# A change to a kernel

A Trainium2 kernel in raw Bass. Each change is traced through the code before it is run; then its result is given, and at the end why.

## The inputs

From the reference program:

~~~python
D_MODEL = 1024
BATCH = 1
SEQ = 256
DEPTH = 1
D_MIX = D_MODEL
HEAD_DIM = 64
RET_WIDTH = D_MIX // 2
SB_WIDTH = D_MIX - RET_WIDTH
N_RET_HEADS = RET_WIDTH // HEAD_DIM
N_SB_HEADS = SB_WIDTH // HEAD_DIM
RET_CHUNK = 128
SB_BLOCK = 128
ROPE_BASE = 10000.0
IN_COLS = 4 * RET_WIDTH + 3 * SB_WIDTH
N_KEYS = 128
N_EXPERTS = N_KEYS * N_KEYS
PEER_HEADS = 8
PEER_TOPK = 16
PEER_QDIM = 256
PEER_HALF = PEER_QDIM // 2
PEER_BLOCK = 128
EPS = 1e-6
N_ATTN_HEADS = 8
N_KV_GROUPS = 2
HEADS_PER_GROUP = N_ATTN_HEADS // N_KV_GROUPS
ATTN_WIDTH = N_ATTN_HEADS * HEAD_DIM
CONV_WIDTH = D_MODEL - ATTN_WIDTH
KV_WIDTH = N_KV_GROUPS * HEAD_DIM
N_BRANCH = 3
CMP_BLOCK = 32
CMP_STRIDE = 16
CMP_HIDDEN = 4 * HEAD_DIM
SEL_BLOCK = 64
SEL_TOPK = 16
WINDOW = 512
Q_BLOCK = 128
CONV_K = 3
D_FF = 4 * D_MODEL
IN_WIDTH = ATTN_WIDTH + 6 * KV_WIDTH + N_BRANCH * N_ATTN_HEADS + 3 * CONV_WIDTH
NEG = -1e30
FORCE_BONUS = 1e4
_drawn_inputs = setup_inputs
def setup_inputs(seed=0):
    out = dict(first_inputs(seed))
    for name, value in second_inputs(seed + 1).items():
        if name != "x":
            out[name + "_2"] = value
    return out
def setup_inputs(seed=0):
    import zlib
    import numpy as np
    out = dict(_drawn_inputs(seed))
    spreads = {}
    factors = {'g_mix_norm_2': 3.368,
     'g_q_2': 8.0,
     'g_k_2': 8.0,
     'b_cmp1_2': 8.0,
     'b_cmp2_2': 38.911,
     'g_out_2': 4.856,
     'g_ffn_norm_2': 4.425}
    for name, (base, spread) in spreads.items():
        noise = np.random.default_rng([zlib.crc32(name.encode()), seed]).standard_normal(out[name].shape)
        drawn = base * np.exp(spread * noise) if base else spread * noise
        out[name] = __import__('jax').numpy.asarray(drawn.astype(out[name].dtype))
    for name, factor in factors.items():
        out[name] = (out[name] * factor).astype(out[name].dtype)
    return out
~~~

## The kernel

This version passes the check below. Parts that the changes do not touch are left out, as marked.

~~~python
# ... lines 1 to 3 stand in the diff
from concourse import mybir
ALU = mybir.AluOpType
ACT = mybir.ActivationFunctionType
AX = mybir.AxisListType
F32 = mybir.dt.float32
F32R = mybir.dt.float32r
U32 = mybir.dt.uint32
I32 = mybir.dt.int32
P = 128
NB = 2
T = NB * P
D = 1024
KC = D // P
HD = 64
NH = 8
HW = NH * HD
CHUNK = 512
SLOT = KC * CHUNK
PARTS = 4
PART = SLOT // PARTS
RING = 2
EPS = 1e-6
PH = 8
PK = 16
NKEY = 128
# ... lines 29 to 38 stand in the diff
NPAIR = CMPW // 2
CF = 256
NG = 2
R = NH // NG
# ... lines 43 to 53 left out
CONST = {}
def constants():
    i = np.arange(P)
    parts = {
        "ident": np.eye(P),
        "ones": np.ones((P, P)),
        "after": i[:, None] > i[None, :],
        "before": i[:, None] < i[None, :],
    }
# ... lines 63 to 73 left out
    half = HD // 2
    parts["freq"] = np.tile(np.float32(10000.0) ** (-np.arange(half, dtype=np.float32) / np.float32(half)), (P, 1))
    parts["iota"] = np.tile(np.arange(NKEY), (P, 1))
    at, out = 0, []
# ... lines 78 to 94 left out
ADA_FIRST = 4
# ... lines 96 to 99 left out
GROUPS = CHUNK // P
M_SHIFT, M_SCALE, M_SHIFT2, M_SCALE2 = 0, KC, 3 * KC, 4 * KC
# ... lines 102 to 109 stand in the diff
    + [x for j in range(1, 8) for x in (("up", j, "act"), ("down", j - 1, None))] + [("down", 7, None)]
)
NTH = {(k, j): n for n, (k, j, _) in enumerate(STREAM)}
def emptied():
    found, count, place = {}, {"act": 0, "dve": 0}, 0
    for n, (_, _, who) in enumerate(STREAM):
        if who:
            count[who] += 1
            found[n] = (place, who, count[who])
            place += 1
    return found
# ... lines 121 to 128 stand in the diff
    def __init__(self, eng, sem):
        self.eng, self.sem, self.n = eng, sem, 0
    def __call__(self, ins):
        self.n += 1
        ins.then_inc(self.sem, 1)
        self.eng.wait_ge(self.sem, self.n)
# ... lines 135 to 137 left out
def two_blocks(nc, a, out, stop=None):
    ctx = ExitStack()
    with ctx:
        def sb(name, shape, dt=F32):
            return ctx.enter_context(nc.sbuf_tensor(name, shape, dt))
        def sem(name):
            return ctx.enter_context(nc.semaphore(name))
# ... lines 145 to 157 left out
        wring = sb("wring", [P, RING, SLOT])
        w_hi = sb("w_hi", [P, PARTS, PART], F32R)
        w_lo = sb("w_lo", [P, PARTS, PART], F32R)
# ... lines 161 to 164 left out
        posf = sb("posf", [P, NB])
        st = sb("st", [P, 10, 16])
# ... lines 167 to 176 stand in the diff
        kcn = sb("kcn", [64, 2, HD])
        kcq = sb("kcq", [64, HD])
# ... lines 179 to 181 left out
        with ExitStack() as peer_only:
            a_hi = peer_only.enter_context(nc.sbuf_tensor("a_hi", [P, 4, T], F32R))
            a_lo = peer_only.enter_context(nc.sbuf_tensor("a_lo", [P, 4, T], F32R))
            peer_arena = peer_only.enter_context(nc.sbuf_tensor("peer_arena", [P, 14336], F32))
        arena = sb("arena", [P, 16384])
        ps = ctx.enter_context(nc.psum_tensor("ps", [P, 8, 512], F32))
        psf = ps[:, :, :].rearrange("p b n -> p (b n)")
        def con(name, *dims):
            lo, hi = CONST[name]
            v = const[:, lo:hi]
            return v
        ident, ones = con("ident"), con("ones")
        PAGES = [pages[:, k * D:(k + 1) * D] for k in range(4)]
# ... lines 195 to 210 left out
        def every_other(v, par):
            return v.rearrange("p (h u d) -> p u h d", u=2, d=HD)[:, par, :, :]
# ... lines 213 to 229 stand in the diff
        topf = spare[:, 0:512].rearrange("p (b h k n) -> p b h k n", b=NB, h=PH, k=2)
        bestf = spare[:, 512:1024].rearrange("p (b k h n) -> p b k h n", b=NB, k=2, h=PH)
# ... lines 232 to 237 stand in the diff
        kT2 = arena[:, o + 1024:o + 2048].rearrange("p (r g t) -> p r g t", r=2, g=NG)
# ... lines 239 to 257 left out
        pcT = spare[:, 1024:1536].rearrange("p (b g t) -> p b g t", b=NB, g=NG)
# ... lines 259 to 266 stand in the diff
        w_in_slot = [sem(f"w_in_slot{k}") for k in range(RING)]
# ... lines 268 to 287 stand in the diff
        def pair(kind, j):
            return 2 * (EMPTIED[NTH[kind, j]][0] % 2)
        def ada_rows(j):
            return a["ada_w"][:, j * CHUNK:(j + 1) * CHUNK].rearrange("(k p) n -> p k n", p=P)
        def ada_landed(eng, j):
            first = j < ADA_FIRST
# ... lines 294 to 303 left out
        def stands(eng, kind, j):
            n = NTH[kind, j]
            if kind in RAW:
                eng.wait_ge(w_used, RAW_BEFORE[n + 1])
            else:
                eng.wait_ge(parts_used, SPLIT_BEFORE[n + 1])
# ... lines 310 to 323 stand in the diff
            part = raw[:, u * PART:(u + 1) * PART]
            return part.rearrange("p (k n) -> p k n", n=CHUNK)[:, :, 0:cols]
        def split_part(kind, v, u, cols=CHUNK):
            if kind in ("wq", "up"):
                return v[:, u, :].rearrange("p (k n) -> p k n", n=P)
            return v[:, u, :].rearrange("p (k n) -> p k n", n=CHUNK)[:, :, 0:cols]
        def bank_set(i):
            return 4 - 4 * (i % 2)
        def column(v, first):
            return lambda k: v[:, first + k:first + k + 1]
        def gain(which):
# ... lines 335 to 362 stand in the diff
            sp.dma_start(adab[:, :], a["ada_b"]).then_inc(ld_c, 16)
            sp.dma_start(adab_rows[:, :], a["ada_b_rows"]).then_inc(ld_c, 16)
            hi = CONST["ones"][1]
            sp.dma_start(const[:, 0:hi], a["const"][:, 0:hi]).then_inc(ld_ident, 16)
            sp.dma_start(x_tok[:, :, :], a["x"].rearrange("(b p) n -> p b n", p=P)).then_inc(ld_x, 16)
            def weights(n):
                kind, j, _ = STREAM[n]
                slot = wring[:, n % RING, :]
                if n >= RING:
                    slot_left(sp, n - RING)
# ... lines 373 to 378 stand in the diff
                elif kind == "down":
                    src = a["w_down"][cols, :].rearrange("(f p) n -> p f n", p=P)
                    dst = slot.rearrange("p (f n) -> p f n", n=D)
                else:
# ... lines 383 to 385 left out
                    src = w[:, j * CHUNK:last].rearrange("(k p) n -> p k n", p=P)
                    dst = slot.rearrange("p (k n) -> p k n", k=KC)[:, :, 0:last - j * CHUNK]
# ... lines 388 to 402 left out
            sp.dma_start(peT[:, :, :], a["pe"]).then_inc(ld_cmp, 16)
            sp.dma_start(cbias[:, :, :], a["b_cmp1"]).then_inc(ld_cmp, 16)
            sp.dma_start(w2[:, :, :, :], a["w_cmp2"].rearrange("v (f p) d -> p v f d", p=P)).then_inc(ld_cmp, 16)
            sp.dma_start(b2[:, :, :], a["b_cmp2"]).then_inc(ld_cmp, 16)
            for n in range(RING, NTH["wq", RING]):
# ... lines 408 to 436 stand in the diff
            sp.wait_ge(S["late_free"], 1)
            sp.dma_start(late[:, 0:3 * HW], a["conv_w"].partition_broadcast(P)).then_inc(ld_late, 16)
# ... lines 439 to 445 left out
        def _(pe):
# ... lines 447 to 449 left out
            def free_banks(n):
                place = EMPTIED[n][0]
                if place >= 2:
                    who, count = BY_PLACE[place - 2]
                    pe.wait_ge(emptied_by[who], count)
                return 2 * (place % 2)
# ... lines 456 to 471 left out
            def ada_gate2(j, bank):
                pe.wait_ge(S["ada_summed"], summed(j))
# ... lines 474 to 483 stand in the diff
                    k = 2 * u + kk
# ... lines 485 to 491 left out
            def column_part(bank, u):
                hi, lo = (v[:, u, :].rearrange("p (k n) -> p k n", n=P) for v in (w_hi, w_lo))
                o = psf[:, bank * 512 + u * T:bank * 512 + (u + 1) * T]
                for k in range(KC):
                    pe.matmul(o, hi[:, k, :], hT_hi[:, k, :], start=(k == 0), stop=False)
                    pe.matmul(o, hi[:, k, :], hT_lo[:, k, :], start=False, stop=False)
                    mm = pe.matmul(o, lo[:, k, :], hT_hi[:, k, :], start=False, stop=(k == KC - 1))
                mm.then_inc(parts_used, 1)
            def row_part(u, first, last):
                hi, lo = (v[:, u, :].rearrange("p (s n) -> p s n", n=512) for v in (w_hi, w_lo))
                for b in range(NB):
                    t = slice(b * P, (b + 1) * P)
                    for half in range(2):
                        o = ps[:, 4 + 2 * b + half, :]
                        pe.matmul(o, a_hi[:, u, t], hi[:, half, :], start=first, stop=False, skip_group_check=True)
                        pe.matmul(o, a_hi[:, u, t], lo[:, half, :], start=False, stop=False, skip_group_check=True)
                        mm = pe.matmul(o, a_lo[:, u, t], hi[:, half, :], start=False, stop=last, skip_group_check=True)
                mm.then_inc(parts_used, 1)
# ... lines 510 to 641 left out
            for j in range(1, 4):
# ... lines 643 to 647 left out
                    pe.wait_ge(S["gate_out"], 2)
# ... lines 649 to 687 stand in the diff
            pe.wait_ge(S["kv_ready"], 1)
# ... lines 689 to 806 left out
        def _(act):
# ... lines 808 to 855 left out
            def empty(kind, j, dst, src, func=ACT.Copy, bias=0.0):
                stands(act, kind, j)
                act.activation(dst, src, func, bias=bias).then_inc(emptied_by["act"], 1)
# ... lines 859 to 916 left out
            def take_scores(j):
                bank = 4 + 2 * (j % 2)
                act.wait_ge(S["sub_done"], j + 1)
                act.copy(score[:, :, 2 * j:2 * j + 2, :].rearrange("p b h n -> p b (h n)"), ps[:, bank:bank + 2, :])\
                    .then_inc(S["sub_out"], 1)
            for j in range(4):
                split(*(("wq", j + 1) if j < 3 else ("dn", 0)))
                b0 = pair("wq", j)
                empty("wq", j, qryT[:, 4 * j:4 * j + 4, :].rearrange("p c t -> p (c t)"),
                      psf[:, b0 * 512:b0 * 512 + 1024])
                if j == 1:
                    act.wait_ge(S["ada_used"], ADA_FIRST + len(ADA))
# ... lines 929 to 994 stand in the diff
                act.activation(ptile[:, b, 0:D], x_tok[:, b, :], ACT.Square, accum_out=st[:, 0, b:b + 1])\
# ... lines 996 to 998 left out
            def take_win2(j):
                b0, n = pair("win2", j), width("win2", j)
# ... lines 1001 to 1092 left out
        def _(pool):
# ... lines 1094 to 1105 left out
            for b in range(NB):
                src = proj[:, b, 0:2 * HW].rearrange("p (h f d) -> p h f d", f=2, d=HD // 2)
                dst = h_tok[:, b, :].rearrange("p (h f d) -> p h f d", f=2, d=HD // 2)
# ... lines 1109 to 1112 left out
                own(pool.tensor_tensor(dst[:, :, 1, :], src[:, :, 1, :], cos, ALU.mult))
                own(pool.tensor_tensor(rot[1], src[:, :, 0, :], sin, ALU.mult))
# ... lines 1115 to 1137 stand in the diff
            pool.wait_ge(emptied_by["act"], emptied_count("win2", 4))
            u = z[:, :, Z_H:Z_H + HW]
# ... lines 1140 to 1156 left out
        def _(dve):
# ... lines 1158 to 1166 left out
            def split(kind, j, acts=None, step=None, parts=range(PARTS)):
                n = NTH[kind, j]
                for u in parts:
                    if acts is not None:
                        act_rest(acts, u, step)
                    dve.wait_ge(split_hi, SPLIT_BEFORE[n] + u + 1)
                    hi, lo = (split_part(kind, v, u, width(kind, j)) for v in (w_hi, w_lo))
                    dve.tensor_tensor(lo, part_of(kind, wring[:, n % RING, :], u, width(kind, j)), hi, ALU.subtract)\
                        .then_inc(split_lo, 1)
# ... lines 1176 to 1336 left out
            def ret_decay(b4):
                dve.wait_ge(S["ret_scores"], b4 + 1)
                for n in range(3):
                    ins = dve.tensor_tensor(tiles[:, b4, n * 512:(n + 1) * 512].rearrange("p (h i) -> p h i", h=4),
# ... lines 1341 to 1376 left out
            for j in range(2):
# ... lines 1378 to 1385 left out
                dve.sem_inc(emptied_by["dve"], 1)
                dve.sem_inc(S["x1_ready"], 1)
            scales(2, NB, D, 6, halves=True)
            split("wq", 0, parts=range(PARTS - 1, PARTS))
            h_round(3, gain=column(modc, M_SCALE2), shift=column(modc, M_SHIFT2))
# ... lines 1391 to 1442 stand in the diff
            for half in range(2):
# ... lines 1444 to 1507 stand in the diff
            stands(dve, "ex", STEPS - 1)
            for b in range(NB):
                own(dve.tensor_tensor(h_tok[:, b, :], psf[:, 1024 * (2 + b):1024 * (3 + b)], GATE2, ALU.mult))
                dve.tensor_tensor(x_tok[:, b, :], x_tok[:, b, :], h_tok[:, b, :], ALU.add).then_inc(S["x2_ready"], 1)
# ... lines 1512 to 1534 left out
            for v in range(2):
                for hi in range(2):
# ... lines 1537 to 1539 left out
                    ins = dve.tensor_tensor(dst, win[:, 0, :, :, hi:hi + NCMP], code, ALU.add)
# ... lines 1541 to 1550 left out
            for r in range(2):
                spread_r = st[:, 9, 4 * r:4 * r + 4].rearrange("p (b g) -> p b g", b=NB)
                own(dve.tensor_tensor(zk[r], zk[r], spread_r.unsqueeze(3).to_broadcast([P, NB, NG, HD]), ALU.mult))
                for b in range(NB):
                    ins = dve.tensor_tensor(kdup[:, b, r, :, :, :],
# ... lines 1556 to 1728 left out
~~~

## The check

Each version is built for the chip and then run in the instruction-level simulator with its race detector on. The run must end, and the outputs must be finite and agree with the reference within bounds. A version can fail by a data race, a semaphore race, a deadlock, NaN or inf, wrong values, a read of memory that it has not written, or a refusal by the build. The simulator fills memory that was never written with NaN and refuses most reads of bytes that still belong to an earlier tile.

## Change 1, to the kernel above

~~~diff
--- before.py
+++ after.py
@@ -1,3 +1,4 @@
+import itertools
 from contextlib import ExitStack
 import numpy as np
 import concourse.bass as bass
@@ -29,10 +30,14 @@
 NE = NKEY * NKEY
 EF = CHUNK // NKEY
 STEPS = NE // CHUNK
-LEAD = 8
 OT = 4
-OB = 4
+OB = 8
 TT = 8
+KEPT = 3
+AHEAD = 4
+TURN_AFTER = 13
+SPREAD_FROM = 15
+SPREAD_LEAD = 2
 NCMP = 15
 CMPW = 32
 CSTEP = 16
@@ -102,8 +107,8 @@
 G_1, G_2, G_MIX, G_OUT, G_FFN = range(5)
 STREAM = (
     [("win", j, "act") for j in WIN] + [("wout", j, "dve") for j in range(2)]
-    + [("wq", j, "act") for j in range(4)] + [("dn", j, "act") for j in range(LEAD)]
-    + [x for j in range(STEPS) for x in ([("dn", j + LEAD, "act")] if j + LEAD < STEPS else []) + [("ex", j, None)]]
+    + [("wq", j, "act") for j in range(4)] + [("dn", j, "act") for j in range(STEPS)]
+    + [("ex", j, None) for j in range(STEPS)]
     + [("win2", j, "act") for j in range(6)] + [("cmp", j, None) for j in range(2)]
     + [("wo", j, "dve") for j in range(2)]
     + [("up", 0, "act")]
@@ -121,8 +126,6 @@
 RAW = ("cmp",)
 SPLIT_BEFORE = [sum(k not in RAW for k, _, _ in STREAM[:n]) * PARTS for n in range(len(STREAM) + 1)]
 RAW_BEFORE = [sum(k in RAW for k, _, _ in STREAM[:n]) for n in range(len(STREAM) + 1)]
-BY_POOL = [NTH["wq", j] for j in range(2, 4)] + [NTH["dn", j] for j in range(LEAD)]
-POOL0, POOL1 = SPLIT_BEFORE[BY_POOL[0]], SPLIT_BEFORE[BY_POOL[-1] + 1]
 EMPTIED = emptied()
 BY_PLACE = {p: (who, c) for p, who, c in EMPTIED.values()}
 class Chain:
@@ -167,10 +170,7 @@
         cbias = sb("cbias", [P, 2, 2])
         w2 = sb("w2", [P, 2, 2, HD])
         b2 = sb("b2", [1, 2, HD])
-        topi = sb("topi", [P, NB, 2, PK], U32)
-        besti1 = sb("besti1", [P, NB, PK], U32)
         besti = sb("besti", [P, NB, 2, PH, PK], U32)
-        cur = sb("cur", [P, 2, 3, OB * OT])
         gatec = sb("gatec", [P, NB, NH, 3])
         mx = sb("mx", [P, 2, NB, R])
         sm = sb("sm", [P, 2, NB, R])
@@ -213,17 +213,16 @@
         h_flat = h_tok[:, :, :].rearrange("p b n -> p (b n)")
         h_full = h_flat.rearrange("p (k t) -> p k t", k=KC)
         qryT = peer_arena[:, 0:16 * T].rearrange("p (c t) -> p c t", c=16)
-        onehot = peer_arena[:, 0:4096].rearrange("p (k s t n) -> p k s t n", k=2, s=OB, t=OT)
+        onehot = peer_arena[:, 0:8192].rearrange("p (s k t n) -> p s k t n", k=2, s=OB, t=OT)
         score = peer_arena[:, 4096:8192].rearrange("p (b h n) -> p b h n", b=NB, h=PH)
         gates_in = peer_arena[:, 4096:8192].rearrange("p (s g f t) -> p s g f t", s=2, g=T // 16, t=16)
         keys = peer_arena[:, 10240:12288].rearrange("p (c n) -> p c n", n=NKEY)
-        acts = [v.rearrange("p (f t) -> p f t", f=EF) for v in
-                [peer_arena[:, 8192 + k * 1024:9216 + k * 1024] for k in range(4)]
-                + PAGES[0:3] + [h_flat[:, 0:1024]]]
+        acts_out = PAGES[0:KEPT]
+        acts_in = [peer_arena[:, 8192 + k * 1024:9216 + k * 1024].rearrange("p (f t) -> p f t", f=EF) for k in range(AHEAD)]
         spread = [v.rearrange("p (n t) -> p n t", t=16) for v in (peer_arena[:, 12288:14336], spare[:, :])]
         pick = peer_arena[:, 0:4096].rearrange("p (b h i j) -> p b h i j", b=NB, h=PH, j=PK)
-        sc2, cand, cand2 = (h_flat[:, k * 512:(k + 1) * 512].rearrange("p (b n) -> p b n", b=NB) for k in range(3))
-        best1 = h_flat[:, 1536:1568].rearrange("p (b n) -> p b n", b=NB)
+        cand, cand2 = (h_flat[:, k * 512:(k + 1) * 512].rearrange("p (b n) -> p b n", b=NB) for k in range(2))
+        topi = h_flat[:, 1024:1536].bitcast(U32).rearrange("p (b h k n) -> p b h k n", b=NB, h=PH, k=2)
         top = h_flat[:, 1568:1632].rearrange("p (b k n) -> p b k n", b=NB, k=2)
         best = h_flat[:, 1632:1888].rearrange("p (b h n) -> p b h n", b=NB, h=PH)
         gsum = h_flat[:, 1888:1904].rearrange("p (b h) -> p b h", b=NB)
@@ -232,6 +231,7 @@
         sel = late[:, 0:768].rearrange("p (b k n) -> p b k n", b=NB, k=3)
         selT = late[:, 768:1536].rearrange("p (k t) -> p k t", k=3)
         gates_dram = nc.dram_tensor("gates_by_expert", (T // 16, P, NKEY * 16), F32, kind="Internal").ap()
+        acts_dram = nc.dram_tensor("acts_by_expert", (STEPS, P, EF * T), F32, kind="Internal").ap()
         z = arena[:, 0:NB * ZW].rearrange("p (b n) -> p b n", b=NB)
         o = NB * ZW
         qT2 = arena[:, o:o + 1024].rearrange("p (c t) -> p c t", c=4)
@@ -259,8 +259,8 @@
         pcs = spare[:, 1536:1792].rearrange("p (c n) -> p c n", n=CSTEP)
         cst = spare[:, 1792:1840].rearrange("p (k c) -> p k c", k=3)
         uT = arena[:, 4096:6144].rearrange("p (s f t) -> p s f t", s=2, f=4)
-        ld_ident, ld_const, ld_x, ld_pos, ld_c, ld_gain, ld_early, ld_keys, ld_gates, ld_late, ld_cmp = (
-            sem(s) for s in ("ld_ident", "ld_const", "ld_x", "ld_pos", "ld_c", "ld_gain", "ld_early", "ld_keys", "ld_gates",
+        ld_ident, ld_const, ld_x, ld_pos, ld_c, ld_gain, ld_early, ld_keys, ld_late, ld_cmp = (
+            sem(s) for s in ("ld_ident", "ld_const", "ld_x", "ld_pos", "ld_c", "ld_gain", "ld_early", "ld_keys",
                              "ld_late", "ld_cmp"))
         ada_in = [sem(f"ada_in{k}") for k in range(ADA_FIRST)]
         ada_later_in = sem("ada_later_in")
@@ -268,20 +268,21 @@
         w_used = sem("w_used")
         split_hi = sem("split_hi")
         split_lo = sem("split_lo")
-        split_lo_pool = sem("split_lo_pool")
         parts_used = sem("parts_used")
         emptied_by = {"act": sem("emptied_by_act"), "dve": sem("emptied_by_dve")}
         dve_own, act_own, pool_own = sem("dve_own"), sem("act_own"), sem("pool_own")
         names = """silu_c h_scaled ada_summed ada_used mod_taken mod_ready gate_out sumsq var std h_ready h_turned h_split tr_done tr_copied_act tr_copied_dve angles trig_ready
         rot_ready ret_scores ret_decayed ret_y ret_y_out ret_gate var_s std_s sbq_ready sb_z sb_exp sb_L sb_ls sb_cum
         sb_logw sb_w sb_y sb_y_out y_ready x1_ready sub_done sub_out
-        tr_hi a_hi_ready a_lo_ready score_max exp_done sel_ready sel_turned cur_ready onehot_raw onehot_ready onehot_used spread_out weighed x2_ready
+        tr_hi a_hi_ready a_lo_ready score_max exp_done sel_ready sel_turned onehot_ready onehot_used spread_out weighed x2_ready
         late_free zrms zstd kv_ready kv_copied blk_ready hdn_out kcmp kvar kstd kcn_ready vcmp_out kct_copied
         s_done s_max p_ready pt_done pt_out o_done o_out cs_done c_max c_exp c_ready c_tr c_out co_done
         u_ready u_shifted conv_out u2_ready x_out stored choose0 choose1""".split()
         S = {n: sem(n) for n in names}
         gates_stored = [sem(f"gates_stored{k}") for k in range(2)]
         gates_landed = [sem(f"gates_landed{k}") for k in range(2)]
+        acts_stored = [sem(f"acts_stored{k}") for k in range(KEPT)]
+        acts_landed = [sem(f"acts_landed{k}") for k in range(AHEAD)]
         block = ctx.enter_context(nc.Block())
         def emptied_count(kind, j):
             return EMPTIED[NTH[kind, j]][2]
@@ -310,14 +311,8 @@
         def slot_left(eng, n):
             if STREAM[n][0] in RAW:
                 eng.wait_ge(w_used, RAW_BEFORE[n + 1])
-            elif n in BY_POOL:
-                eng.wait_ge(split_lo_pool, SPLIT_BEFORE[n + 1] - POOL0)
             else:
-                eng.wait_ge(split_lo, rests(SPLIT_BEFORE[n + 1]))
-        def rests(parts):
-            if isinstance(parts, int) and parts <= POOL0:
-                return parts
-            return parts - (POOL1 - POOL0)
+                eng.wait_ge(split_lo, SPLIT_BEFORE[n + 1])
         def part_of(kind, raw, u, cols=CHUNK):
             if kind in ("wq", "up"):
                 return raw.rearrange("p (k n) -> p k n", n=CHUNK)[:, :, u * P:(u + 1) * P]
@@ -335,28 +330,6 @@
             return lambda k: gains[:, which, k:k + 1]
         def width(kind, j):
             return min(CHUNK, ZW - j * CHUNK) if kind == "win2" else CHUNK
-        down0, down_next, out_next = NTH["dn", 0], NTH["dn", LEAD], EMPTIED[NTH["dn", LEAD]][2]
-        TURNS = (STEPS - LEAD) // LEAD
-        def part0(i):
-            return i * (2 * PARTS) + SPLIT_BEFORE[down_next]
-        def slot_parts(i):
-            if has_down(i):
-                return part0(i), part0(i) + PARTS
-            return None, SPLIT_BEFORE[NTH["ex", i]]
-        def ring_turn(i, up):
-            if not isinstance(i, int):
-                n = down_next + up
-                return n % RING, i * 16 + 16 * (n // RING + 1)
-            n = NTH["ex", i] if up else NTH["dn", i + LEAD]
-            return n % RING, 16 * (n // RING + 1)
-        def expert_steps(fori, body):
-            with fori(0, TURNS) as turn:
-                for k in range(LEAD):
-                    body(turn * LEAD + k, k)
-            for i in range(TURNS * LEAD, STEPS):
-                body(i, i % LEAD)
-        def has_down(i):
-            return not isinstance(i, int) or i + LEAD < STEPS
         @block.sync
         def _(sp):
             sp.dma_start(csilu[:, 0, :], a["c"]).then_inc(ld_c, 16)
@@ -373,6 +346,9 @@
                 cols = slice(j * CHUNK, (j + 1) * CHUNK)
                 if kind == "dn":
                     src, dst = a["peer_down"][j * P:(j + 1) * P, :], slot
+                elif kind == "ex":
+                    src = a["peer_up"][cols, :].rearrange("(f p) n -> p f n", p=P)
+                    dst = slot.rearrange("p (f n) -> p f n", n=D)
                 elif kind == "cmp":
                     src = a["w_cmp1"][j].rearrange("(m p) n -> p m n", p=P)
                     dst = slot.rearrange("p (m n) -> p m n", n=CF)
@@ -408,29 +384,32 @@
                 weights(n)
             sp.wait_ge(S["h_ready"], 4)
             sp.dma_start(keys.rearrange("p c n -> p (c n)"), a["keys"]).then_inc(ld_keys, 16)
-            for n in range(NTH["wq", RING], down_next):
+            def gates_back(turn):
+                sp.dma_start(gates_in[:, turn % 2, :, :, :].rearrange("p g f t -> p g (f t)"),
+                             gates_dram[:, :, turn * 2 * EF * 16:(turn + 1) * 2 * EF * 16].rearrange("g p n -> p g n"))\
+                    .then_inc(gates_landed[turn % 2], 16)
+            def acts_back(j):
+                sp.wait_ge(acts_stored[j % KEPT], 16 * (j // KEPT + 1))
+                sp.dma_start(acts_in[j % AHEAD].rearrange("p f t -> p (f t)"), acts_dram[j])\
+                    .then_inc(acts_landed[j % AHEAD], 16)
+            for n in range(NTH["wq", RING], NTH["dn", STEPS - 3]):
                 weights(n)
-            def expert_slots(i, k):
-                down, up = slot_parts(i)
-                if has_down(i):
-                    par, _ = ring_turn(i, 0)
-                    if isinstance(i, int):
-                        slot_left(sp, NTH["dn", i + LEAD] - RING)
-                    elif k == 0:
-                        slot_left(sp, down_next - RING)
-                        sp.wait_ge(split_lo, rests(down - PARTS))
-                    else:
-                        sp.wait_ge(split_lo, rests(down - PARTS))
-                    sp.dma_start(wring[:, par, :], a["peer_down"][bass.ds(i * P + LEAD * P, P), :])\
-                        .then_inc(w_in_slot[par], 16)
-                par, _ = ring_turn(i, 1)
-                if k == 0 and not isinstance(i, int):
-                    slot_left(sp, down_next + 1 - RING)
-                sp.wait_ge(split_lo, rests(up - PARTS))
-                sp.dma_start(wring[:, par, :].rearrange("p (f n) -> p f n", n=D),
-                             a["peer_up"][bass.ds(i * CHUNK, CHUNK), :].rearrange("(f p) n -> p f n", p=P))\
-                    .then_inc(w_in_slot[par], 16)
-            expert_steps(sp.Fori, expert_slots)
+            for u in range(2):
+                sp.wait_ge(gates_stored[u], 16 * (T // 32))
+            for turn in range(2):
+                gates_back(turn)
+            for j in range(AHEAD):
+                acts_back(j)
+            for n in range(NTH["dn", STEPS - 3], NTH["ex", 2]):
+                weights(n)
+            for j in range(2, STEPS):
+                weights(NTH["ex", j])
+                if j + 2 >= AHEAD and j + 2 < STEPS:
+                    sp.wait_ge(S["a_lo_ready"], (j + 3 - AHEAD) * PARTS)
+                    acts_back(j + 2)
+                    if j % 2 == 0:
+                        sp.wait_ge(S["weighed"], j)
+                        gates_back(j // 2 + 1)
             first_late = NTH["win2", 0]
             for n in range(first_late, first_late + RING):
                 weights(n)
@@ -474,10 +453,7 @@
                 pe.matmul(ps[:, bank, :], ones, sum_place[j], start=True, stop=False)
                 ada_bias(j, bank)
             def split_landed(n, u):
-                if n in BY_POOL:
-                    pe.wait_ge(split_lo_pool, SPLIT_BEFORE[n] - POOL0 + u + 1)
-                else:
-                    pe.wait_ge(split_lo, rests(SPLIT_BEFORE[n] + u + 1))
+                pe.wait_ge(split_lo, SPLIT_BEFORE[n] + u + 1)
             def token_part(kind, u, bank, cols):
                 hi, lo = (split_part(kind, v, u, cols) for v in (w_hi, w_lo))
                 for kk in range(2):
@@ -649,39 +625,38 @@
                 key_scores(j - 1)
             by_columns("dn", 0)
             key_scores(3)
-            for j in range(1, LEAD):
+            for j in range(1, TURN_AFTER + 1):
                 by_columns("dn", j)
             pe.wait_ge(S["sel_ready"], NB)
             for b in range(NB):
                 for k in range(3):
                     mm = pe.transpose(ps[:, 4 + b, k * P:(k + 1) * P], sel[:, b, k, :], ident)
             mm.then_inc(S["sel_turned"], 1)
-            with pe.Fori(0, T // (2 * OB * OT)) as turn:
-                for q in range(2 * OB):
-                    pe.wait_ge(S["onehot_ready"], turn * (2 * OB) + (q + 1))
-                    if q % 2 == 0:
-                        pe.wait_ge(S["spread_out"], turn * OB + (q // 2 + 1))
+            def spread_products(turn):
+                if turn >= 2:
+                    pe.wait_ge(S["spread_out"], turn - 1)
+                for q in (2 * turn, 2 * turn + 1):
+                    pe.wait_ge(S["onehot_ready"], q + 1)
                     for t in range(OT):
-                        at = (4 + 2 * (q // 2 % 2)) * 512 + (q % 2 * OT + t) * NKEY
-                        mm = pe.matmul(psf[:, at:at + NKEY], onehot[:, 1, q % OB, t, :], onehot[:, 0, q % OB, t, :],
+                        at = (4 + 2 * (turn % 2)) * 512 + (q % 2 * OT + t) * NKEY
+                        mm = pe.matmul(psf[:, at:at + NKEY], onehot[:, q % OB, 1, t, :], onehot[:, q % OB, 0, t, :],
                                        start=True, stop=True)
                     mm.then_inc(S["onehot_used"], 1)
-            pe.wait_ge(S["spread_out"], 2 + T // TT)
-            for bank in range(4, 8):
-                pe.matmul(ps[:, bank, 0:P], ones[0:1, :], con("after")[0:1, :], start=True, stop=False,
-                          skip_group_check=True)
-            def expert_products(i, k):
-                down, up = slot_parts(i)
-                if has_down(i):
-                    pe.wait_ge(emptied_by["act"], i + (out_next - 2))
-                    for u in range(PARTS):
-                        pe.wait_ge(split_lo, rests(down + (u + 1)))
-                        column_part(2 * ((EMPTIED[down0][0] + k + LEAD) % 2), u)
+            for j in range(TURN_AFTER + 1, STEPS):
+                n = NTH["dn", j]
+                bank = free_banks(n)
                 for u in range(PARTS):
-                    pe.wait_ge(S["a_lo_ready"], i * PARTS + (u + 1))
-                    pe.wait_ge(split_lo, rests(up + (u + 1)))
-                    row_part(u, False, False)
-            expert_steps(pe.Fori, expert_products)
+                    split_landed(n, u)
+                    column_part(bank, u)
+                    turn = (j - SPREAD_FROM) * PARTS + u + SPREAD_LEAD
+                    if 0 <= turn < T // TT:
+                        spread_products(turn)
+            pe.wait_ge(S["spread_out"], T // TT)
+            for j in range(STEPS):
+                for u in range(PARTS):
+                    pe.wait_ge(S["a_lo_ready"], j * PARTS + u + 1)
+                    split_landed(NTH["ex", j], u)
+                    row_part(u, j == 0 and u == 0, j == STEPS - 1 and u == PARTS - 1)
             turn_x(6)
             for j in range(3):
                 by_tokens("win2", j, 4 if j == 0 else None)
@@ -929,66 +904,53 @@
                     act.copy(GATE2, psf[:, 6 * 512:6 * 512 + D]).then_inc(S["gate_out"], 1)
                 if j >= 1:
                     take_scores(j - 1)
-            def down_gelu(k):
-                b0 = 2 * ((EMPTIED[down0][0] + k) % 2)
-                act.activation(acts[k % LEAD].rearrange("p f t -> p (f t)"), psf[:, b0 * 512:b0 * 512 + 1024],
-                               ACT.Gelu).then_inc(emptied_by["act"], 1)
-            split("dn", 1)
-            stands(act, "dn", 0)
-            down_gelu(0)
-            take_scores(3)
-            for j in range(1, LEAD - 1):
-                split("dn", j + 1)
-                stands(act, "dn", j)
+            def down_gelu(j):
+                b0 = pair("dn", j)
+                if j >= KEPT:
+                    act.wait_ge(acts_stored[j % KEPT], 16 * (j // KEPT))
+                empty("dn", j, acts_out[j % KEPT], psf[:, b0 * 512:b0 * 512 + 1024], ACT.Gelu)
+            def store_acts(j):
+                act.wait_ge(emptied_by["act"], emptied_count("dn", j))
+                act.dma_start(acts_dram[j], acts_out[j % KEPT]).then_inc(acts_stored[j % KEPT], 16)
+            def take_spread(turn):
+                group, e = turn // 2, turn % 2
+                u = group % 2
+                if e == 0 and group >= 2:
+                    act.wait_ge(gates_stored[u], 16 * (group // 2))
+                act.wait_ge(S["onehot_used"], 2 * turn + 2)
+                at = (4 + 2 * e) * 512
+                act.copy(spread[u][:, :, e * TT:(e + 1) * TT],
+                         psf[:, at:at + TT * NKEY].rearrange("p (t n) -> p n t", n=NKEY)).then_inc(S["spread_out"], 1)
+            def store_spread(group):
+                act.wait_ge(S["spread_out"], 2 * group + 2)
+                act.dma_start(gates_dram[group].rearrange("p n -> p n"),
+                              spread[group % 2].rearrange("p n t -> p (n t)")).then_inc(gates_stored[group % 2], 16)
+            for j in range(STEPS):
+                for u in range(PARTS):
+                    if j + 1 < STEPS:
+                        split("dn", j + 1, parts=[u])
+                    else:
+                        act.wait_ge(S["weighed"], 1)
+                        split("ex", 0, acts_in[0], parts=[u])
+                    turn = (j - SPREAD_FROM) * PARTS + u + SPREAD_LEAD
+                    if 0 <= turn < T // TT:
+                        if turn >= 2 and turn % 2 == 0:
+                            store_spread(turn // 2 - 1)
+                        take_spread(turn)
+                    elif turn == T // TT:
+                        store_spread(turn // 2 - 1)
                 down_gelu(j)
-                if j == LEAD - 3:
+                if j == 0:
+                    take_scores(3)
+                if j >= 1:
+                    store_acts(j - 1)
+                if j + 1 == TURN_AFTER - 2:
                     act.wait_ge(S["score_max"], NB)
                     act.activation(sel[:, :, 2, :], sel[:, :, 2, :], ACT.Exp).then_inc(S["exp_done"], 1)
-            stands(act, "dn", LEAD - 1)
-            act.wait_ge(S["sel_turned"], 1)
-            down_gelu(LEAD - 1)
-            act.sem_inc(S["spread_out"], 2)
-            for u in range(2):
-                act.sem_inc(gates_stored[u], 16)
-            act.sem_inc(gates_landed[0], 16)
-            with act.Fori(0, T // (4 * TT)) as turn:
-                for q in range(4):
-                    group, e, u = turn * 4 + q, q % 2, q // 2
-                    if e == 0:
-                        act.wait_ge(gates_stored[u], turn * 16 + 16)
-                    act.wait_ge(S["onehot_used"], turn * 8 + (OB + 2 * q + 2))
-                    at = (4 + 2 * e) * 512
-                    act.copy(spread[u][:, :, e * TT:(e + 1) * TT],
-                             psf[:, at:at + TT * NKEY].rearrange("p (t n) -> p n t", n=NKEY)).then_inc(S["spread_out"], 1)
-                    if e == 1:
-                        act.wait_ge(S["spread_out"], group + 3)
-                        act.dma_start(gates_dram[bass.ds(turn * 2 + u, 1), :, :].rearrange("g p n -> p (g n)"),
-                                      spread[u].rearrange("p n t -> p (n t)")).then_inc(gates_stored[u], 16)
-            def expert_split(i, k, up, parts, last_up=None):
-                par, landed = ring_turn(i, up)
-                act.wait_ge(w_in_slot[par], landed)
-                for u in range(PARTS):
-                    if last_up is not None:
-                        act.wait_ge(parts_used, last_up + (u + 1))
-                        act.copy(a_hi[:, u, :], acts[k][:, u, :]).then_inc(S["a_hi_ready"], 1)
-                    act.wait_ge(parts_used, parts + (u + 1 - PARTS))
-                    act.copy(w_hi[:, u, :], wring[:, par, u * PART:(u + 1) * PART]).then_inc(split_hi, 1)
-            def expert_acts(i, k):
-                down, up = slot_parts(i)
-                if has_down(i):
-                    expert_split(i, k, 0, down)
-                act.wait_ge(S["weighed"], i + 1)
-                expert_split(i, k, 1, up, (down if has_down(i) else up) - PARTS)
-                if has_down(i):
-                    act.wait_ge(parts_used, up)
-                    act.wait_ge(S["a_lo_ready"], i * PARTS + PARTS)
-                    down_gelu((k + LEAD) % LEAD)
-                if k % 2 == 0 and not (isinstance(i, int) and i + 2 >= STEPS):
-                    act.wait_ge(S["weighed"], i + 1)
-                    act.dma_start(gates_in[:, (k // 2 + 1) % 2, :, :, :].rearrange("p g f t -> p g (f t)"),
-                                  gates_dram[:, :, bass.ds(i * (EF * 16) + 2 * EF * 16, 2 * EF * 16)]
-                                  .rearrange("g p n -> p g n")).then_inc(gates_landed[(k // 2 + 1) % 2], 16)
-            expert_steps(act.Fori, expert_acts)
+            store_acts(STEPS - 1)
+            for j in range(1, STEPS):
+                act.wait_ge(S["weighed"], j + 1)
+                split("ex", j, acts_in[j % AHEAD], NTH["ex", j - 1])
             split("win2", 0)
             for b in range(NB):
                 act.wait_ge(S["x2_ready"], b + 1)
@@ -1115,23 +1077,6 @@
                 pool.tensor_tensor(dst[:, :, 1, :], dst[:, :, 1, :], rot[1], ALU.add).then_inc(S["rot_ready"], 1)
             for j in ADA[3:]:
                 ada_weights(j)
-            for n in BY_POOL:
-                for u in range(PARTS):
-                    pool.wait_ge(split_hi, SPLIT_BEFORE[n] + u + 1)
-                    hi, lo = (split_part(STREAM[n][0], v, u) for v in (w_hi, w_lo))
-                    pool.tensor_tensor(lo, part_of(STREAM[n][0], wring[:, n % RING, :], u), hi, ALU.subtract)\
-                        .then_inc(split_lo_pool, 1)
-            with pool.Fori(0, T // (2 * OB * OT)) as turn:
-                for q in range(2 * OB):
-                    e = q % OB
-                    pool.wait_ge(S["onehot_raw"], turn * (2 * OB) + (q + 1))
-                    pool.tensor_tensor(onehot[:, 1, e, :, :], onehot[:, 1, e, :, :],
-                                       cur[:, q // OB, 2, e * OT:(e + 1) * OT].unsqueeze(2).to_broadcast([P, OT, NKEY]),
-                                       ALU.mult).then_inc(S["onehot_ready"], 1)
-            for u in range(2):
-                pool.wait_ge(gates_stored[u], 16 + 16 * (T // (4 * TT)))
-            pool.dma_start(gates_in[:, 0, :, :, :].rearrange("p g f t -> p g (f t)"),
-                           gates_dram[:, :, 0:2 * EF * 16].rearrange("g p n -> p g n")).then_inc(ld_gates, 16)
             pool.wait_ge(S["h_turned"], 8)
             own(pool.memset(sh1[0:1, 0, :], 0.0))
             own(pool.memset(sh2[0:2, 0, :], 0.0))
@@ -1391,52 +1336,52 @@
             sum_rows(10)
             split("wq", 1)
             sum_rows(11)
+            split("wq", 2)
             class TwoChains:
                 def __init__(self):
                     self.sems, self.n = [S["choose0"], S["choose1"]], 0
-                def __call__(self, op):
+                def __call__(self, op, between=None):
                     for b in range(NB):
                         if self.n:
                             dve.wait_ge(self.sems[b], self.n)
                         op(b).then_inc(self.sems[b], 1)
+                        if between:
+                            between()
                     self.n += 1
-                def finish(self):
+                def settle(self):
                     for b in range(NB):
                         dve.wait_ge(self.sems[b], self.n)
-                        dve.sem_clear(self.sems[b])
-                    self.n = 0
             both = TwoChains()
+            placed = itertools.count(SPLIT_BEFORE[NTH["wq", 3]])
+            def next_rest():
+                part = next(placed) - SPLIT_BEFORE[NTH["wq", 3]]
+                kind, j, _ = STREAM[NTH["wq", 3] + part // PARTS]
+                split(kind, j, parts=[part % PARTS])
             def top16(vals, work, values, index):
                 both(lambda b: dve.max(values(b)[:, 0:8], vals(b)))
                 both(lambda b: dve.max_index(index(b)[:, 0:8], values(b)[:, 0:8], vals(b)))
+                next_rest()
                 both(lambda b: dve.match_replace(work(b), values(b)[:, 0:8], vals(b), -3.0e38))
                 both(lambda b: dve.max(values(b)[:, 8:16], work(b)))
                 both(lambda b: dve.max_index(index(b)[:, 8:16], values(b)[:, 8:16], work(b)))
-            with dve.Fori(0, PH // 2) as turn:
-                dve.wait_ge(S["sub_out"], turn + 1)
-                for hh in range(2):
-                    head = turn * 2 + hh
-                    both(lambda b: dve.tensor_copy(sc2[:, b, :], score[:, b, bass.ds(head, 1), :]
-                                                   .rearrange("p c n -> p (c n)")))
-                    for half in range(2):
-                        top16(lambda b: sc2[:, b, half * NKEY:(half + 1) * NKEY], lambda b: cand2[:, b, 0:NKEY],
-                              lambda b: top[:, b, half, :], lambda b: topi[:, b, half, :])
-                    both(lambda b: dve.tensor_tensor(cand[:, b, :].rearrange("p (i j) -> p i j", i=PK),
-                                                     top[:, b, 0, :].unsqueeze(2).to_broadcast([P, PK, PK]),
-                                                     top[:, b, 1, :].unsqueeze(1).to_broadcast([P, PK, PK]), ALU.add))
-                    top16(lambda b: cand[:, b, :], lambda b: cand2[:, b, :], lambda b: best1[:, b, :],
-                          lambda b: besti1[:, b, :])
-                    both(lambda b: dve.tensor_copy(topf[:, b, bass.ds(head, 1), :, :].rearrange("p h k n -> p (h k) n"),
-                                                   topi[:, b, :, :]))
-                    both(lambda b: dve.tensor_copy(best[:, b, bass.ds(head, 1), :].rearrange("p h n -> p (h n)"),
-                                                   best1[:, b, :]))
-                    both(lambda b: dve.tensor_copy(besti[:, b, 0, bass.ds(head, 1), :].rearrange("p h n -> p (h n)"),
-                                                   besti1[:, b, :]))
-                both.finish()
+                next_rest()
+            for head in range(PH):
+                if head % 2 == 0:
+                    dve.wait_ge(S["sub_out"], head // 2 + 1)
+                for half in range(2):
+                    top16(lambda b: score[:, b, head, half * NKEY:(half + 1) * NKEY], lambda b: cand2[:, b, 0:NKEY],
+                          lambda b: top[:, b, half, :], lambda b: topi[:, b, head, half, :])
+                both(lambda b: dve.tensor_tensor(cand[:, b, :].rearrange("p (i j) -> p i j", i=PK),
+                                                 top[:, b, 0, :].unsqueeze(2).to_broadcast([P, PK, PK]),
+                                                 top[:, b, 1, :].unsqueeze(1).to_broadcast([P, PK, PK]), ALU.add))
+                top16(lambda b: cand[:, b, :], lambda b: cand2[:, b, :], lambda b: best[:, b, head, :],
+                      lambda b: besti[:, b, 0, head, :])
             gate = [sel[:, b, 2, :].rearrange("p (h k) -> p h k", h=PH) for b in range(NB)]
+            both.settle()
             for b in range(NB):
                 dve.tensor_tensor(gate[b], best[:, b, :, :], best[:, b, :, 0:1].to_broadcast([P, PH, PK]), ALU.subtract)\
                     .then_inc(S["score_max"], 1)
+            both(lambda b: dve.tensor_copy(topf[:, b], topi[:, b]))
             both(lambda b: dve.tensor_scalar(besti[:, b, 1, :, :], besti[:, b, 0, :, :], 15, None, ALU.bitwise_and))
             both(lambda b: dve.tensor_scalar(besti[:, b, 0, :, :], besti[:, b, 0, :, :], 4, None, ALU.logical_shift_right))
             both(lambda b: dve.tensor_copy(bestf[:, b, :, :, :], besti[:, b, :, :, :]))
@@ -1444,64 +1389,50 @@
                 both(lambda b: dve.tensor_tensor(pick[:, b], bestf[:, b, half, :, :].unsqueeze(3)
                                                  .to_broadcast([P, PH, PK, PK]),
                                                  con("iota")[:, 0:PK].unsqueeze(1).unsqueeze(1)
-                                                 .to_broadcast([P, PH, PK, PK]), ALU.is_equal))
+                                                 .to_broadcast([P, PH, PK, PK]), ALU.is_equal), next_rest)
                 both(lambda b: dve.tensor_tensor(pick[:, b], pick[:, b], topf[:, b, :, half, :].unsqueeze(2)
-                                                 .to_broadcast([P, PH, PK, PK]), ALU.mult))
+                                                 .to_broadcast([P, PH, PK, PK]), ALU.mult), next_rest)
                 both(lambda b: dve.tensor_reduce(sel[:, b, half, :].rearrange("p (h k) -> p h k", h=PH), pick[:, b],
-                                                 AX.X, ALU.add))
+                                                 AX.X, ALU.add), next_rest)
             dve.wait_ge(S["exp_done"], 1)
             both(lambda b: dve.tensor_reduce(gsum[:, b, :], gate[b], AX.X, ALU.add))
             both(lambda b: dve.reciprocal(gsum[:, b, :], gsum[:, b, :]))
-            both.finish()
+            both.settle()
             for b in range(NB):
                 dve.tensor_tensor(gate[b], gate[b], gsum[:, b, :].unsqueeze(2).to_broadcast([P, PH, PK]), ALU.mult)\
                     .then_inc(S["sel_ready"], 1)
+            for u in range(PARTS):
+                next_rest()
             dve.wait_ge(S["sel_turned"], 1)
             own(dve.tensor_copy(selT.rearrange("p k (b t) -> p k b t", b=NB),
                                 ps[:, 4:6, 0:3 * P].rearrange("p b (k t) -> p k b t", k=3)))
-            dve.sem_inc(S["onehot_used"], OB)
-            with dve.Fori(0, T // (2 * OB * OT)) as turn:
-                for q in range(2 * OB):
-                    e, u = q % OB, q // OB
-                    dve.wait_ge(S["onehot_used"], turn * (2 * OB) + (q + 1))
-                    if e == 0:
-                        dve.tensor_copy(cur[:, u, :, :],
-                                        selT[:, :, bass.ds(turn * (2 * OB * OT) + u * OB * OT, OB * OT)])\
-                            .then_inc(S["cur_ready"], 1)
-                        dve.wait_ge(S["cur_ready"], turn * 2 + (u + 1))
-                    dve.tensor_tensor(onehot[:, :, e, :, :],
-                                      con("iota").unsqueeze(1).unsqueeze(1).to_broadcast([P, 2, OT, NKEY]),
-                                      cur[:, u, 0:2, e * OT:(e + 1) * OT].unsqueeze(3).to_broadcast([P, 2, OT, NKEY]),
-                                      ALU.is_equal).then_inc(S["onehot_raw"], 1)
+            for q in range(T // OT):
+                if q % 2 == 0:
+                    next_rest()
+                if q >= OB:
+                    dve.wait_ge(S["onehot_used"], q - OB + 1)
+                for t in range(OT):
+                    at = q * OT + t
+                    first, second, weight = (selT[:, k, at:at + 1] for k in range(3))
+                    dve.tensor_scalar(onehot[:, q % OB, 0, t, :], con("iota"), first, None, ALU.is_equal)
+                    ins = dve.tensor_scalar(onehot[:, q % OB, 1, t, :], con("iota"), second, weight, ALU.is_equal, ALU.mult)
+                ins.then_inc(S["onehot_ready"], 1)
             dve.sem_inc(S["late_free"], 1)
-            def weigh(i, k):
-                act_k = acts[k].rearrange("p f (g t) -> p f g t", t=16)
-                gates = gates_in[:, k // 2 % 2, :, (k % 2) * EF:(k % 2 + 1) * EF, :].rearrange("p g f t -> p f g t")
-                dve.wait_ge(emptied_by["act"], i + (out_next - LEAD))
-                if k == 0:
-                    dve.wait_ge(ld_gates, 16)
-                landed = 16 * (i // 4 + 1) if isinstance(i, int) else i * 4 + (16 - 4 * k + 16 * (k // 4))
-                dve.wait_ge(gates_landed[k // 2 % 2], landed)
-                dve.tensor_tensor(act_k, act_k, gates, ALU.mult).then_inc(S["weighed"], 1)
+            for n in range(next(placed), SPLIT_BEFORE[NTH["ex", 0]]):
+                split("dn", STEPS - 1 - (SPLIT_BEFORE[NTH["ex", 0]] - 1 - n) // PARTS, parts=[n % PARTS])
+            def weigh(j):
+                act_j = acts_in[j % AHEAD].rearrange("p f (g t) -> p f g t", t=16)
+                gates = gates_in[:, j // 2 % 2, :, (j % 2) * EF:(j % 2 + 1) * EF, :].rearrange("p g f t -> p f g t")
+                dve.wait_ge(acts_landed[j % AHEAD], 16 * (j // AHEAD + 1))
+                dve.wait_ge(gates_landed[j // 2 % 2], 16 * (j // 4 + 1))
+                dve.tensor_tensor(act_j, act_j, gates, ALU.mult).then_inc(S["weighed"], 1)
             def act_rest(source, u, step):
                 dve.wait_ge(S["a_hi_ready"], step * PARTS + (u + 1))
                 dve.tensor_tensor(a_lo[:, u, :], source[:, u, :], a_hi[:, u, :], ALU.subtract)\
                     .then_inc(S["a_lo_ready"], 1)
-            def expert_rests(i, up, parts, source=None, step=None):
-                par, _ = ring_turn(i, up)
-                for u in range(PARTS):
-                    if source is not None:
-                        act_rest(source, u, step)
-                    dve.wait_ge(split_hi, parts + (u + 1))
-                    dve.tensor_tensor(w_lo[:, u, :], wring[:, par, u * PART:(u + 1) * PART], w_hi[:, u, :],
-                                      ALU.subtract).then_inc(split_lo, 1)
-            def expert_acts(i, k):
-                down, up = slot_parts(i)
-                if has_down(i):
-                    expert_rests(i, 0, down)
-                weigh(i, k)
-                expert_rests(i, 1, up, acts[k], i)
-            expert_steps(dve.Fori, expert_acts)
+            for j in range(STEPS):
+                weigh(j)
+                split("ex", j, acts_in[j % AHEAD], j)
             for v in (hdnT, hdnV, vbd, pcmp):
                 own(dve.memset(v, 0.0))
             split("win2", 0, parts=range(PARTS - 1))
~~~

### Trace

1. Hunks in order.
   - Import of itertools; `LEAD` removed; `OB` becomes 8; `KEPT`, `AHEAD`, `TURN_AFTER`, `SPREAD_FROM`, `SPREAD_LEAD` added.
   - `STREAM`: all 32 `dn`, then all 32 `ex`.
   - `BY_POOL` removed; `topi`, `besti1`, `cur` removed.
   - Views: `onehot` over peer_arena 0:8192, `acts_out` = PAGES 0..2, `acts_in` 8192:12288, `topi` in h_flat 1024:1536; new `acts_dram`.
   - Semaphores: `acts_stored`, `acts_landed` added; `split_lo_pool`, `ld_gates`, `cur_ready`, `onehot_raw` removed.
   - `slot_left` simplified; Fori helpers removed.
   - Sync: static weight loads, `gates_back`, `acts_back`.
   - PE: spread products interleaved into `dn`, banks 4–7.
   - ACT: gelu, acts stores, spread copies and gates stores interleaved.
   - Pool: rests, one-hot weighting and gates load removed.
   - DVE: `next_rest` inside top-k, one-hots by `tensor_scalar`, static expert loop.

2. Does the number of rests match the stream? `placed` starts at `SPLIT_BEFORE[NTH["wq", 3]]`; `wq` 2 is split just before. The 8 heads use 3 `top16` of 2 rests each: 48. The pick stage has 2 halves × 3 calls × 2 blocks: 12, giving 60. Four more make 64, the one-hot loop 32, giving 96. There are 4 + 32·4 = 132 parts; the tail loop covers 96..131. Its first n gives `31 - 35//4` = 23, and part 96 is tile 24 after `wq` 3, which is `dn` 23. Exact.

3. Can the top-k stall on ACT? Head 0 needs `sub_out` 1, taken by ACT after emptying `wq` 1. Its six rests are `wq` 3 and `dn` 0 parts 0–1; ACT splits those needing only that the previous tile was used. Head 6 needs `sub_out` 4, from `take_scores(3)` after `down_gelu(0)`; that needs `dn` 0's lows, given by head 1. `dve.wait_ge(S["score_max"]...)` sits on ACT at j = 10: it has split `dn` 11 and needs `dn` 10 used; 48 rests end at `dn` 10 part 3. DVE then raises `score_max` without another ACT step. `exp_done` follows. No cycle here. (The `score_max` wait quoted belongs to ACT: `act.wait_ge(S["score_max"], NB)`.)

4. Is PE starved at `pe.wait_ge(S["sel_ready"], NB)`? It has done `dn` 0..13, which is parts up to 59, exactly the 60 rests before `sel_ready`. Closes.

5. Spread interleave. On PE, turn k follows part 62+k and needs `onehot_ready` 2k+2. DVE makes that after rest 64+k, whose high half ACT writes once part 60+k is used. ACT splits part 66+k, then runs `take_spread(k)`. First: k = 0 at `dn` 14, u = 2; DVE needs `dn` 15 part 0, which ACT splits after `dn` 14 part 0. Middle, k = 10: DVE part 74 was split by ACT before `take_spread(8)`, and PE waits only `spread_out` 9, turns 0..8. Last: k = 31 at `dn` 22, u = 1; `turn == T // TT` at u = 2 stores group 15. `down_gelu(j)` comes after turn (j-15)·4+5, which PE issues after `dn` j part 3. One-hot reuse waits `q - OB + 1`, four turns back. No cycle found.

6. PSUM. Transposes use banks 4 and 5, DVE copies them under `own`, and turn 0 waits on one-hots issued afterwards. Turn k writes banks 4 + 2(k%2) and the next, after turn k-2 was copied. `row_part` starts banks 4–7 after `spread_out` 32 with `start` true once per bank. The old clearing matmuls are replaced by that flag, which on the Trainium skill's PSUM page clears the whole bank's bits over the quadrants written; each bank holds one group. Closes.

7. SBUF aliases. `pick` overwrites `qryT` after all `sub_out`. `onehot` overwrites `pick` and `score`, all read by DVE earlier, the picks settled. `gates_in` (4096:8192) is loaded only after both `gates_stored` reach 128, hence after every one-hot use. `acts_in` covers `keys`, loaded after the same wait. `spread[1]` is `spare`, holding `topf` and `bestf`, read before the first one-hot. `topi` does not meet `cand` (0:512), `cand2` (512:1024) or `top` (1568).

8. PAGES 0..2 are now written from `dn` 0 instead of `dn` 4. Could ADA data still be there? ACT has passed `act.wait_ge(S["ada_used"], ADA_FIRST + len(ADA))` in `wq` 1. Other users of the pages are in omitted lines, a small residue.

9. Acts ring. Store j follows `wait_ge(emptied_by["act"], ...)`; gelu j waits `16 * (j // KEPT)`, the previous store of that page. `acts_back(3)` waits `acts_stored[0]` at 32. Each semaphore has one DMA in flight, as the Trainium skill's DMA page demands. `acts_back(j + 2)` waits `(j - 1)·4` lows, so steps 0..j-2 have left the buffer, including ACT's reads through `a_hi_ready`. `acts_landed` threshold `16·(j//4+1)` agrees.

10. Gates ring. At even j, `gates_back(j//2+1)` waits `weighed` j, so both tiles of turn j//2-1 are consumed. j = 28 loads turn 15. `16·(j//4+1)` gives 32 for j = 4, turn 2. Exact.

11. Sync order. It stops before `dn` 29's weights until the gates are stored; that happens at j = 22, with loads through `dn` 28. Then `ex` 2 waits `ex` 0's lows, needing `weighed` 1 from acts 0 and gates 0, already loaded. `weighed` 2 needs only `ex` 0 finished. `ex` 31 follows. No cycle.

12. `late_free`: formerly `selT` was copied with a completed `cur_ready`; now `tensor_scalar` reads `selT` directly and `dve.sem_inc(S["late_free"], 1)` may fire before the last read ends. Does the `late` DMA race? Sync reaches it after `gates_stored` 128, which follows ACT copies, PE products and `onehot_ready`. Ordered by that chain.

13. Operands: the two pointer scalars of `tensor_scalar` have the same dtype (both are fp32), as the Trainium skill's VectorE page asks, and (iota == second)·weight matches the old product. `topi` is bitcast at equal width. Space shrinks.

14. Pool now reaches `h_turned` 8 sooner. Where `sh1` lies and what 8 counts are omitted; no printed line shows a conflict. ACT's `split` signature with `parts` is also omitted.

15. No fault stands. The riskiest access is the reload of `acts_in` from DRAM, closed by `sp.wait_ge(S["a_lo_ready"], (j + 3 - AHEAD) * PARTS)`; the tight spread interleave balances. Residual doubt rests on the omitted users of the pages and `sh1`. The forecast is a pass.

Verdict before the run: it passes the check (chance of passing: 77 in 100).

### Result

The version passed the check. It also gave the right result on a Trainium2 chip.

## Why change 1 passed

A near version was refused by the build:

~~~text
AssertionError: ran out of SBUF while allocating tensor peer_arena (dt.float32[128, 14336]); need 57344B, have 56288B (base=173056, top=229344)
  line 1657, in kernel: two_blocks(nc, aps, out)
  line 186, in two_blocks: peer_arena = peer_only.enter_context(nc.sbuf_tensor("peer_arena", [P, 14336], F32))
~~~

From that version to this one:

~~~diff
--- before.py
+++ after.py
@@ -171,5 +171,4 @@
         w2 = sb("w2", [P, 2, 2, HD])
         b2 = sb("b2", [1, 2, HD])
-        topi = sb("topi", [P, NB, PH, 2, PK], U32)
         besti = sb("besti", [P, NB, 2, PH, PK], U32)
         gatec = sb("gatec", [P, NB, NH, 3])
@@ -224,4 +223,5 @@
         pick = peer_arena[:, 0:4096].rearrange("p (b h i j) -> p b h i j", b=NB, h=PH, j=PK)
         cand, cand2 = (h_flat[:, k * 512:(k + 1) * 512].rearrange("p (b n) -> p b n", b=NB) for k in range(2))
+        topi = h_flat[:, 1024:1536].bitcast(U32).rearrange("p (b h k n) -> p b h k n", b=NB, h=PH, k=2)
         top = h_flat[:, 1568:1632].rearrange("p (b k n) -> p b k n", b=NB, k=2)
         best = h_flat[:, 1632:1888].rearrange("p (b h n) -> p b h n", b=NB, h=PH)
~~~

The tightest place is SBUF. `top16` now writes every head's indices to `topi(b, head, half)`, so that `both(lambda b: dve.tensor_copy(topf[:, b], topi[:, b]))` can convert them once at the end. That makes `topi` 2·8·2·16 = 512 words, or 2048 B per partition, against 256 B for the old one.

The near version allocated it separately with `sb("topi", [P, NB, PH, 2, PK], U32)`. The message states that `peer_arena` then needed 57344 B and had 56288 B, which is 1056 B short. The rule that decides it is that allocator bound, taken from the message.

The passing version makes `topi` a view, `h_flat[:, 1024:1536].bitcast(U32)`. This gives back 2048 B, so by that arithmetic 992 B remain. Against the kernel before the change, the old `topi`, `besti1` and `cur` free 256 + 128 + 384 = 768 B.

The view is sound among the printed neighbours. `cand` and `cand2` end at column 1024 and `top` begins at 1568. The columns formerly belonged to the third of `sc2, cand, cand2`, and `sc2` is gone because `top16` reads `score` directly. `topf` is copied out of `topi` before the picks read it. Matching word sizes make the bitcast legal.

The trace in hindsight. The forecast was right. Steps 7 and 13 bear on the decisive place: step 7 clears `topi` of `cand`, `cand2` and `top`, and step 13 says "Space shrinks", which is true (768 B) but not summed. The trace did not see that the view itself makes it fit.

Step 3 is false in "`dve.wait_ge(S["score_max"]...)` sits on ACT": the line is `act.wait_ge(S["score_max"], NB)`, as that step's last sentence corrects. The other recounted figures hold: 96 of 132 rests, turn k after part 62+k, 128 on each `gates_stored`.

Steps 8 and 14 rested on left-out users of the pages and of `sh1`; the run shows no fault there.

To carry over. When a change keeps per-head results that a loop used to overwrite, count the grown buffer in bytes, and if it becomes a view of an existing tile, check its columns and lifetime against every printed neighbour.
